# A change to a kernel

A Trainium2 kernel in raw Bass. Each change is traced through the code before it is run; then its result is given, and at the end why.

## The inputs

From the reference program:

~~~python
D_MODEL = 1024
BATCH = 1
SEQ = 256
DEPTH = 1
DEC_BATCH = 1
DEC_SEQ = 64
PAST_LEN = 128
CHUNK = 64
QBLOCK = 128
GLA_HEADS = 4
GLA_DK = D_MODEL // 8
GLA_DV = D_MODEL // 4
GLA_LOW_RANK = 16
GLA_TAU = 16.0
SB_HEADS = 16
SB_DH = D_MODEL // SB_HEADS
N_GROUPS = 4
EXPERTS_PER_GROUP = 8
N_EXPERTS = N_GROUPS * EXPERTS_PER_GROUP
TOP_K_IN_GROUP = 2
EXPERT_FF = D_MODEL // 2
DEEPNORM_ALPHA = (2.0 * DEPTH) ** 0.25
DEEPNORM_BETA = (8.0 * DEPTH) ** -0.25
LN_EPS = 1e-5
GLA_QK = GLA_HEADS * GLA_DK
GLA_V = GLA_HEADS * GLA_DV
SB_W = SB_HEADS * SB_DH
IN_SPLITS = (GLA_QK, GLA_QK, GLA_V, GLA_V, GLA_LOW_RANK, SB_W, SB_W, SB_W, D_MODEL, D_MODEL)
IN_WIDTH = sum(IN_SPLITS)
IN_OFFSETS = tuple(int(o) for o in np.cumsum(IN_SPLITS)[:-1])
kernel_name = "streaming_gla_stickbreak_hmoe"
~~~

The reference program's inputs, by name, type and shape:

~~~text
x_prompt: float32 [1, 256, 1024]
x_sample: float32 [1, 64, 1024]
cache_sb_k: float32 [1, 1, 128, 16, 64]
cache_sb_v: float32 [1, 1, 128, 16, 64]
state_gla: float32 [1, 1, 4, 128, 256]
c_prompt: float32 [1, 1024]
c_sample: float32 [1, 1024]
w_cond: float32 [1, 1024, 6144]
b_cond: float32 [1, 6144]
w_in: float32 [1, 1024, 8208]
w_gla_a2: float32 [1, 16, 512]
b_gla_a: float32 [1, 512]
gla_norm_g: float32 [1, 4, 256]
w_branch_a: float32 [1, 1024, 1024]
w_branch_b: float32 [1, 1024, 1024]
w_out: float32 [1, 1024, 1024]
ln1_g: float32 [1, 1024]
ln1_b: float32 [1, 1024]
w_group: float32 [1, 1024, 4]
b_group: float32 [1, 4]
w_router: float32 [1, 1024, 32]
b_router: float32 [1, 32]
w_exp_gate: float32 [1, 32, 1024, 512]
w_exp_up: float32 [1, 32, 1024, 512]
w_exp_down: float32 [1, 32, 512, 1024]
ln2_g: float32 [1, 1024]
ln2_b: float32 [1, 1024]
~~~

## The kernel

This version passes the check below. Parts that the changes do not touch are left out, as marked.

~~~python
from contextlib import ExitStack
import concourse.bass as bass
from concourse import mybir
F32 = mybir.dt.float32
F32R = mybir.dt.float32r
BF16 = mybir.dt.bfloat16
I32 = mybir.dt.int32
ALU = mybir.AluOpType
ACT = mybir.ActivationFunctionType
AXX = mybir.AxisListType.X
P = 128
D = 1024
KT = D // P
SEQ, DSEQ, PAST = 256, 64, 128
T = SEQ + DSEQ
TR = (128, 128, 64)
TC = (slice(0, 128), slice(128, 256), slice(256, 320))
GH, DK, DV = 4, 128, 256
SH, SD = 16, 64
RANK = 16
# ... lines 21 to 23 left out
FT = FF // P
# ... lines 25 to 30 left out
SLOTS = 64
OVER = (2 * T) // SLOTS
ROUNDS = -(-T // SLOTS) - 1
CB = 512
CW = KT * CB
DENSE_RING = 2
HI_SLOT, COND_SLOT = 2, 3
RING = 9
LAST_ORDER = (0, 2, 1)
LEVELS = 8
# ... lines 41 to 46 stand in the diff
    def chunk(matrix, col, slot=None):
        if slot is None:
            slot = sum(c[2] < DENSE_RING for c in chunks) % DENSE_RING
        chunks.append((matrix, col, slot))
    def cond(c, slot=None):
        chunk("cond", c * CB, slot)
        groups.append(("cr", c, "act", len(chunks) - 1))
        turns.append(("ct", c, "act", None))
    def turned():
        groups.extend(turns)
# ... lines 57 to 79 left out
    for name, first in (("ga", 2048), ("gta", 6160), ("gtb", 7184)):
        for i in range(KT):
            project(name, i, "in", first)
            if n % 3 == 1:
                cond(4 + n // 3, COND_SLOT)
# ... lines 85 to 90 left out
GROUPS, DENSE = projection_groups()
ND = len(DENSE)
PROJ_BANKS = 3
PROJECTIONS = [n for n, g in enumerate(GROUPS) if g[0] not in EXTRA + ("lra",)]
def group_index(name, i):
    return [g[:2] for g in GROUPS].index((name, i))
def taken_count(upto, engine):
    return sum(g[2] == engine for g in GROUPS[:upto + 1])
def build(nc, a, out):
    ctx = ExitStack()
    with ctx:
        def sb(name, shape, dt=F32, stack=ctx):
            return stack.enter_context(nc.sbuf_tensor(name, shape, dt))
        def sem(name):
            return ctx.enter_context(nc.semaphore(name))
        ident = sb("ident", [P, P])
# ... lines 107 to 122 left out
        cols = sb("cols", [P, 72])
# ... lines 124 to 128 left out
        mv = sb("mv", [P, 12, 2])
        rstd = sb("rstd", [P, 12])
# ... lines 131 to 134 left out
        w_lo = [sb(f"w_lo{i}", [P, KT, CB], F32R, s0_) for i in range(DENSE_RING)]
        w_hi = sb("w_hi", [P, KT, CB], F32R, s0_)
        s0_.close()
        ring = [sb(f"ring{i}", [P, CW]) for i in range(DENSE_RING + 1)]
# ... lines 139 to 151 left out
        s1_.close()
        mtmp = sb("mtmp", [P, 2, 512], F32, s1)
        mtmp_s = sb("mtmp_s", [DSEQ, GH, DSEQ], F32, s1)
# ... lines 155 to 158 left out
        s1_.close()
# ... lines 160 to 165 left out
        ab = [sb(f"ab{i}", [P, 512], F32, s1) for i in range(2)]
        s1_ = ExitStack()
        sp_lo = [sb(f"sp_lo{i}", [P, 512], F32R, s1_) for i in range(2)]
        s1_.close()
        sp_ = [sb(f"sp{i}", [P, 512], F32, s1) for i in range(2)]
        wgt = [sb(f"wgt{i}", [P, 512], F32, s1) for i in range(2)]
        s1_ = ExitStack()
        w_lra_lo = sb("w_lra_lo", [P, KT, RANK], F32R, s1_)
        s1_.close()
        w_lra = sb("w_lra", [P, KT, RANK], F32, s1)
        crow = sb("crow", [P, P], F32, s1)
        lraT = ab[1][0:32, 0:T]
        wa2 = sp_[1][0:32, :]
        rows = ab[0][:, 0:P]
        xt = vb
        xn = on
        ck = wgt
        ke = pd[0]
        htmp = [pd[k % 2][:, k // 2, :] for k in range(KT)]
        vtmp = [sp_[0][:, 0:T], ab[0][:, 0:T]]
        ob_hi, ob_lo = h_hi, h_lo1
        ket = la
        s1.close()
        s2 = ExitStack()
        s2_ = ExitStack()
        m_hi = sb("m_hi", [P, KT, T], F32R, s2_)
        m_lo = sb("m_lo", [P, KT, T], F32R, s2_)
        s2_.close()
# ... lines 194 to 199 left out
        cond_slot = sb("cond_slot", [P, CW], F32, s2_)
# ... lines 201 to 203 left out
        s2_.close()
        oa_lo = sb("oa_lo", [P, KT, T], F32R, s2)
        kbtok = sb("kbtok", [P, 3, D], F32, s2)
        s2.close()
# ... lines 208 to 211 left out
        s3.close()
        ring += [sb(f"ring{i}", [P, CW]) for i in range(DENSE_RING + 1, RING)]
# ... lines 214 to 241 left out
        s4.close()
        xrow = [sb(f"xrow{i}", [P, CB]) for i in range(3)]
        xg = hf[:, 1, 0:CB].rearrange("p (q c s) -> p q c s", q=4, c=2)
        gs = hf[:, 0, 0:FF]
        ystage = [sb(f"ystage{i}", [P, CB]) for i in range(3)]
        he = sb("he", [P, FT, SLOTS])
        diag = ystage[1]
        lgT = ystage[0][0:NG + E, 0:T]
        comb = [ring[3 + t // 2][:, (t % 2) * 2 * D:(t % 2 + 1) * 2 * D] for t in range(3)]
        ln2 = ring[5][:, 0:2 * D].rearrange("p (a d) -> p a d", a=2)
        ybuf = nc.dram_tensor("expert_rows", [4 * T, CB], F32, kind="Internal").ap()
        hbuf = nc.dram_tensor("expert_inputs", [2 * T, CB], F32, kind="Internal").ap()
        bank = [ctx.enter_context(nc.psum_tensor(f"bank{i}", [P, 512], F32)) for i in range(8)]
        names = """const_ready rows_in x_in lra_in misc_in vecs_in x1_in cols_t silu_ready mod_ready xn_ready xn_t xt_ready
            h_dve h_act h_pool hi_ready lo_ready lra_hi lra_lo h_moved ob_hi_ready ob_lo_ready cond_in
            proj_ready taken_act taken_dve xla_ps la_ready b_ps b_ready dec_ready exp_ready pd_ready lev_ps
            lev_taken lev_added kd_ready ke_ready ke_t ket_ready st_ps st_ready qe_ready go_ps go_ready ck_t
            ck_ready z_ready l_ready sp_ready rest_ready w_ready o_ready o_taken kb_t kb_tok on_ready on_t
            oa_ready oa_hi_ready oa_lo_ready sig_ready m_ready m_hi_ready m_lo_ready gm_t gm_added norm_ready
            norm_t hf_out gathered0 gathered1 gathered2 sidx_ready h2_dve h2_act lgt_ps lgt_ready lg_ps lg_ready ex_in ex_out rank_in rank_ps hb_t hb_ready
            flag_ready xr_ps pick_ready plan_ps plan_ready gfr_in gfr_ps gf_ready onehot_ready
            xg_t xg_ready gu_ps gs_ready hrow_ready he_t he_ready down_ps ys_ready scattered0
            scattered1 scattered2 index_ps weighted summed_pool gated_pool comb_in0 comb_in1 comb_in2 vcol_ready
            pcol_ready fin_ready stored act_chain dve_chain pool_chain gla_stored rstd_ready nrm_sum pe_passed
            pool_passed""".split()
        S = {n: sem(n) for n in names}
        chunk_in = [sem(f"chunk_in{i}") for i in range(RING)]
        class Chain:
            def __init__(self, eng, s):
                self.eng, self.s, self.n = eng, s, 0
            def add(self, ins):
                self.n += 1
                return ins.then_inc(self.s, 1)
            def done(self):
                self.eng.wait_ge(self.s, self.n)
# ... lines 277 to 289 stand in the diff
               "out": a["w_out"][0]}
        block = ctx.enter_context(nc.Block())
        @block.sync
        def _(sp):
            def expert_chunk(e, q, slot):
                s = chunk_in[slot]
                dst = ring[slot]
                if q < 2:
                    w = (a["w_exp_gate"], a["w_exp_up"])[q][0]
                    src = w[bass.ds(e, 1)].rearrange("e (p k) n -> p (e k n)", k=KT)
                    sp.dma_start(dst[:, :], src).then_inc(s, 16)
                else:
                    src = a["w_exp_down"][0][bass.ds(e, 1)].rearrange("e (p f) n -> p (e f n)", f=FT)
                    sp.dma_start(dst[:, :], src).then_inc(s, 16)
            sp.dma_start(rows[0:8, :], a["c_prompt"].rearrange("a (k p) -> (a k) p", p=P)).then_inc(S["rows_in"], 16)
# ... lines 305 to 310 stand in the diff
                    return group_index("ga", 0)
# ... lines 312 to 317 stand in the diff
                if slot == COND_SLOT and len(before) == 1:
# ... lines 319 to 326 stand in the diff
            expert_chunk(1, 2, 8)
            for q in range(3):
                sp.wait_ge(*consumed(max(n for n in range(ND) if DENSE[n][2] == q) if q < DENSE_RING else ND - 1))
                expert_chunk(0, q, q)
            sp.wait_ge(S["stored"], 32)
            sp.wait_ge(*consumed(ND - 1))
            expert_chunk(1, 0, 6)
            sp.wait_ge(S["gm_t"], 6)
            expert_chunk(2, 1, 4)
            expert_chunk(2, 2, 5)
            sp.wait_ge(S["hb_t"], 6)
            expert_chunk(2, 0, 3)
            with sp.Fori(0, E // 3 - 1) as it:
                for r in range(3):
                    for q in range(3):
                        sp.wait_ge(S[USED[q]], it * 3 + (r + 1))
                        expert_chunk(it * 3 + (3 + r), q, base(r) + q)
            for e in (30, 31):
                for q in range(3):
                    sp.wait_ge(S[USED[q]], e - 2)
                    expert_chunk(e, q, base(e) + q)
            sp.wait_ge(S["plan_ready"], 1)
            n_over = sp.value_load(plan_i[0:1, 2 * OVER:2 * OVER + 1], min_val=0, max_val=OVER)
            with sp.If(n_over > 0):
                with sp.Fori(0, n_over) as i:
                    e = sp.value_load(plan_i[0:1, bass.ds(i, 1)], min_val=0, max_val=E - 1)
                    for q in range(3):
                        sp.wait_ge(S[USED[q]], i + E)
                        expert_chunk(e, q, q)
                sp.nop()
            with sp.Else():
                sp.nop()
        @block.gpsimd
        def _(pool):
# ... lines 361 to 365 left out
            ch.add(pool.memset(ident[:, :], 0.0))
            ch.add(pool.memset(eps_col[:, :], EPS))
            ch.add(pool.memset(lraT, 1.0))
            ch.add(pool.memset(mv[:, :, :], 1.0))
            ch.add(pool.memset(silu_c[:, :, :], 0.0))
            select(ident[:, :], [[-1, P]], 0, 1, 1.0, ALU.not_equal)
            ch.done()
            pool.nop().then_inc(S["const_ready"], 1)
# ... lines 374 to 395 left out
            def iota(dst, width, pattern, base, cm):
# ... lines 397 to 399 left out
                ch.add(pool.tensor_copy(dst, iota_i[:, 0:width]))
# ... lines 401 to 407 left out
            ch.add(pool.memset(vb[DSEQ:P, 2, :], 0.0))
# ... lines 409 to 422 left out
            pool.nop().then_inc(S["const_ready"], 1)
            def rest(upto):
                while rests[0] < min(upto, len(PROJECTIONS)):
                    n = rests[0]
                    slot, c = DENSE[GROUPS[PROJECTIONS[n]][3]][2], slice((n % 4) * P, (n % 4 + 1) * P)
                    raw = ring[slot][:, :].rearrange("p (k n) -> p k n", k=KT)
                    pool.wait_ge(S["hi_ready"], n + 1)
                    pool.tensor_tensor(w_lo[slot][:, :, c], raw[:, :, c], w_hi[:, :, c].bitcast(F32), ALU.subtract)\
# ... lines 431 to 434 left out
            pool.tensor_tensor(w_lra_lo[:, :, :], w_lra[:, :, :], w_lra_hi[:, :, :].bitcast(F32), ALU.subtract)\
                .then_inc(S["lra_lo"], 1)
            for k in range(1, KT, 2):
                pool.wait_ge(S["h_act"], k // 2 + 1)
                pool.tensor_tensor(h_lo1[:, k, :], htmp[k], h_hi[:, k, :].bitcast(F32), ALU.subtract)\
# ... lines 440 to 455 left out
            pool.dma_start(x1[:, 0:2, :], a["x_prompt"][0].rearrange("(t p) d -> p t d", p=P)).then_inc(S["x1_in"], 16)
            pool.dma_start(x1[0:64, 2, :], a["x_sample"][0]).then_inc(S["x1_in"], 16)
            rest(PROJECTIONS.index(group_index("ba", 0)) + 3)
            pool.dma_start(w_route[:, :, 0:NG], a["w_group"][0].rearrange("(k p) n -> p k n", p=P)).then_inc(S["x1_in"], 16)
            pool.dma_start(w_route[:, :, NG:NG + E], a["w_router"][0].rearrange("(k p) n -> p k n", p=P)).then_inc(S["x1_in"], 16)
            rest(PROJECTIONS.index(group_index("ba", 0)) + 4)
            pool.dma_start(b_route[0:NG, :], a["b_group"].rearrange("a n -> n a")).then_inc(S["x1_in"], 16)
            pool.dma_start(b_route[NG:NG + E, :], a["b_router"].rearrange("a n -> n a")).then_inc(S["x1_in"], 16)
            rest(PROJECTIONS.index(group_index("out", 0)))
            pool.dma_start(ln1[:, 0, :], a["ln1_g"][0].partition_broadcast(P)).then_inc(S["vecs_in"], 16)
            pool.dma_start(ln1[:, 1, :], a["ln1_b"][0].partition_broadcast(P)).then_inc(S["vecs_in"], 16)
            rest(len(PROJECTIONS))
            def gather(n, r, b, before):
                pool.wait_ge(S["sidx_ready"], n + 1)
                if before:
# ... lines 471 to 501 left out
            pool.dma_start(ln2[:, 0, :], a["ln2_g"][0].partition_broadcast(P)).then_inc(S["vecs_in"], 16)
            pool.dma_start(ln2[:, 1, :], a["ln2_b"][0].partition_broadcast(P)).then_inc(S["vecs_in"], 16)
# ... lines 504 to 521 left out
                    .then_inc(S[f"comb_in{t}"], 16)
            pool.wait_ge(S["weighted"], 3)
            y1 = comb[1][:, 0:D]
            pool.tensor_tensor(y1, y1, comb[1][:, D:2 * D], ALU.add).then_inc(S["summed_pool"], 1)
            pool.wait_ge(S["summed_pool"], 1)
            pool.tensor_tensor(y1, y1, gf_rows[:, 0, :], ALU.mult).then_inc(S["gated_pool"], 1)
        @block.scalar
        def _(act):
            ch = Chain(act, S["act_chain"])
            X = nc.scalar
# ... lines 532 to 538 stand in the diff
            X.activation(silu_c[:, :, 0:2], bank[7][:, 0:16].rearrange("p (g k) -> p k g", g=2), ACT.Silu).then_inc(S["silu_ready"], 1)
            g = [0]
            def take(name, i):
                n = g[0]
                assert GROUPS[n][:2] == (name, i)
                src = bank[n % PROJ_BANKS]
                act.wait_ge(S["proj_ready"], n + 1)
                if name == "cr":
                    ins = X.activation(crow[:, :], src[:, 0:P], ACT.Copy)
                elif name == "ct":
                    ins = X.activation(mod[:, 4 * i:4 * i + 4, :], src[:, 0:P].rearrange("p (m c) -> p m c", c=32)[:, :, 0:2],
                                       ACT.Copy)
                elif name == "lra":
                    ins = X.activation(lraT[0:RANK, :], src[0:RANK, 0:T], ACT.Copy)
                elif name == "qa":
                    ins = X.activation(qa[:, i, :], src[:, 0:T], ACT.Copy, scale=DK ** -0.5)
                elif name == "qb":
                    ins = X.activation(qb[:, i, :], src[:, 0:T], ACT.Copy, scale=SD ** -0.5)
                elif name == "ka":
                    ins = X.activation(ka[:, i, :], src[:, 0:T], ACT.Copy)
                elif name == "kb":
                    ins = X.activation(kb[:, i, 0:T], src[:, 0:T], ACT.Copy)
                elif name in ("va", "vb"):
                    ins = X.activation(vtmp[i % 2], src[:, 0:T], ACT.Copy)
                elif name in ("vat", "vbt"):
                    dst = va if name == "vat" else vb
                    X.activation(dst[:, 0:2, i * P:i * P + P], src[:, 0:2 * P].rearrange("p (t d) -> p t d", t=2), ACT.Copy)
                    ins = X.activation(dst[0:64, 2, i * P:i * P + P], src[0:64, 2 * P:3 * P], ACT.Copy)
                else:
                    dst = {"ga": ga, "gta": gta, "gtb": gtb}[name]
                    ins = X.activation(dst[:, i, :], src[:, 0:T], ACT.Copy)
                ins.then_inc(S["taken_act"], 1)
# ... lines 571 to 573 left out
            def extras():
                while GROUPS[g[0]][0] in EXTRA:
                    take(*GROUPS[g[0]][:2])
            def deviation(i0, n):
                X.activation(rstd[:, i0:i0 + n], mv[:, i0:i0 + n, 1], ACT.Sqrt, bias=eps_col[:, 0:1])\
                    .then_inc(S["rstd_ready"], 1)
            act.wait_ge(S["nrm_sum"], 1)
            deviation(0, 3)
            def take_cond(order):
                for c in order:
# ... lines 584 to 590 stand in the diff
                    ch.add(X.activation(htmp[k][:, c], htmp[k][:, c], ACT.Identity, bias=mod[:, k, g_:g_ + 1],
                                        scale=mod[:, KT + k, g_:g_ + 1]))
                ch.done()
                X.activation(h_hi[:, k, :], htmp[k], ACT.Copy).then_inc(S["h_act"], 1)
            act.wait_ge(S["xt_ready"], 10)
            act.wait_ge(S["mod_ready"], 1)
            modulate(1)
            modulate(3)
            take_cond(COND_ORDER[2:4])
            act.wait_ge(S["mod_ready"], 2)
            modulate(5)
            modulate(7)
            act.dma_start(s0[:, :, :], a["state_gla"][0, 0].rearrange("h k v -> k h v")).then_inc(S["misc_in"], 16)
            def high(n):
                if n >= len(PROJECTIONS):
                    return
                i = GROUPS[PROJECTIONS[n]][3]
                c = slice((n % 4) * P, (n % 4 + 1) * P)
                act.wait_ge(*arrived(i))
                if n >= 4:
                    act.wait_ge(S["proj_ready"], PROJECTIONS[n - 4] + 1)
                raw = ring[DENSE[i][2]][:, :].rearrange("p (k n) -> p k n", k=KT)
                X.activation(w_hi[:, :, c], raw[:, :, c], ACT.Copy).then_inc(S["hi_ready"], 1)
            for n in range(3):
                high(n)
            act.dma_start(cv[:, :], a["cache_sb_v"][0, 0].rearrange("s h d -> s (h d)")).then_inc(S["misc_in"], 16)
            act.dma_start(ck[0][:, :], a["cache_sb_k"][0, 0].rearrange("s h d -> s (h d)")[:, 0:512]).then_inc(S["misc_in"], 16)
            act.dma_start(ck[1][:, :], a["cache_sb_k"][0, 0].rearrange("s h d -> s (h d)")[:, 512:D]).then_inc(S["misc_in"], 16)
# ... lines 619 to 641 left out
            for i, (name, j) in enumerate(second):
# ... lines 643 to 646 left out
                if i == 19:
                    act.wait_ge(S["lev_ps"], LEVELS + 1)
                    for h in range(GH):
                        X.activation(pd[0][:, h, 0:SEQ], bt[:, h, 0:SEQ], ACT.Exp, scale=-1.0, bias=bt[:, h, SEQ - 1:SEQ])
                        X.activation(pd[0][:, h, SEQ:T], bt[:, h, SEQ:T], ACT.Exp, scale=-1.0, bias=bt[:, h, T - 1:T])
                        last = X.activation(pd[1][:, h, 0:DSEQ], bt[:, h, SEQ:T], ACT.Exp)
# ... lines 653 to 660 left out
            for p in range(2):
                act.wait_ge(S["st_ready"], p + 3)
                act.dma_start(out["gla_state_sample"][0, 0].rearrange("h k v -> k h v")[:, 2 * p:2 * p + 2, :],
                              ab[p][:, :].rearrange("p (h v) -> p h v", h=2)).then_inc(S["gla_stored"], 16)
            act.wait_ge(S["nrm_sum"], 2)
            deviation(0, 12)
            def soft(h):
                b = ab[h % 2]
# ... lines 669 to 694 left out
            assert GROUPS[g[0]][0] == "bb"
            first = PROJECTIONS.index(g[0])
            act.wait_ge(S["proj_ready"], g[0])
            for j in range(KT):
                act.wait_ge(S["o_taken"], j + 1)
                X.activation(ob_hi[:, j, :], obT[:, j, :], ACT.Copy).then_inc(S["ob_hi_ready"], 1)
# ... lines 701 to 706 left out
            for j in range(KT):
# ... lines 708 to 710 left out
                X.activation(oa_hi[:, j, :], ga[:, j, :], ACT.Copy).then_inc(S["oa_hi_ready"], 1)
# ... lines 712 to 714 left out
            for j in range(KT):
# ... lines 716 to 719 left out
                X.activation(m_hi[:, j, :], gta[:, j, :], ACT.Copy).then_inc(S["m_hi_ready"], 1)
# ... lines 721 to 731 left out
            def modulated_rows(n):
                t, c = divmod(n, 2)
                act.wait_ge(S["hb_t"], n + 1)
                dst = hf[0:TR[t], t, :].rearrange("r (b p q) -> r p b q", b=2, q=4)[:, 64 * c:64 * c + 64]
                X.activation(dst, bank[5 + n % 3][0:TR[t], :].rearrange("r (p b q) -> r p b q", b=2, q=4), ACT.Copy)\
# ... lines 737 to 758 left out
            def rows_out(n, b, before):
                act.wait_ge(S["down_ps"], n + 1)
                if before is not None:
                    act.wait_ge(S[f"scattered{b}"], before * 16)
                X.activation(ystage[b][:, :], bank[3][:, :], ACT.Copy).then_inc(S["ys_ready"], 1)
            def step(n, b, before):
                silu(n)
                rows_out(n, b, before)
# ... lines 767 to 785 left out
            for t in range(3):
                m = TR[t]
                act.wait_ge(S[f"comb_in{t}"], 16)
                for k in range(2 if t == 1 else 1):
                    y = comb[t][0:m, k * D:k * D + D]
                    X.activation(y, y, ACT.Copy, scale=wts[0:m, k, t:t + 1]).then_inc(S["weighted"], 1)
# ... lines 792 to 794 left out
            for i, t in enumerate(LAST_ORDER):
                act.wait_ge(S["fin_ready"], i + 1)
                dst = out["y_prompt"][0][t * P:t * P + P, :] if t < 2 else out["y_sample"][0]
                act.dma_start(dst, x1[0:TR[t], t, :]).then_inc(S["stored"], 16)
            act.wait_ge(S["stored"], 16 * 5)
        @block.tensor
        def _(pe):
            mm = nc.tensor.matmul
            cur = [0]
            def chunk():
                while DENSE[cur[0]][0] != "cond":
                    cur[0] += 1
                i = cur[0]
                pe.wait_ge(*arrived(i))
                cur[0] += 1
# ... lines 810 to 815 stand in the diff
                n = g[0]
                if n >= PROJ_BANKS:
                    who = GROUPS[n - PROJ_BANKS][2]
                    pe.wait_ge(S["taken_act" if who == "act" else "taken_dve"], taken_count(n - PROJ_BANKS, who))
                return bank[n % PROJ_BANKS]
            def close(ins):
                g[0] += 1
                ins.then_inc(S["proj_ready"], 1)
            def cond_rows():
                w = chunk()
                b = free_bank()
                for k in range(KT):
                    for m in range(4):
                        last = mm(b[32 * m:32 * m + 32, 0:P], silu_c[:, k, :], w[:, k, m * P:m * P + P], start=(k == 0),
                                  stop=(k == KT - 1), skip_group_check=True)
                close(last)
            def cond_turn():
# ... lines 833 to 839 stand in the diff
                    {"cr": cond_rows, "ct": cond_turn}.get(name, lambda: value_turn(name, i))()
            def value_turn(name, i):
                pe.wait_ge(S["taken_act"], taken_count(group_index(name[:2], i), "act"))
                b = free_bank()
                for t in range(3):
                    last = nc.tensor.transpose(b[0:TR[t], t * P:t * P + P], vtmp[i % 2][:, TC[t]], ident[:, :])
                close(last)
            pe.wait_ge(S["silu_ready"], 1)
            cond_rows()
            cond_turn()
            pe.wait_ge(S["xn_ready"], 3)
# ... lines 851 to 862 stand in the diff
                cond_turn()
            def three(b, c, hi, lo, x_hi, x_lo, first=False):
                for k in range(KT):
                    if first:
                        pe.wait_ge(S["h_pool" if k % 2 else "h_dve"], k // 2 + 1)
                    mm(b, hi[:, k, c], x_hi[:, k, :], start=(k == 0), stop=False)
                    mm(b, hi[:, k, c], x_lo[:, k, :], start=False, stop=False)
                    last = mm(b, lo[:, k, c], x_hi[:, k, :], start=False, stop=(k == KT - 1))
                return last
            def feat(x_hi, x_lo):
# ... lines 873 to 875 left out
                close(three(b[:, 0:T], slice((n % 4) * P, (n % 4 + 1) * P), w_hi, w_lo[DENSE[GROUPS[g[0]][3]][2]], x_hi, x_lo))
            pe.wait_ge(S["lra_lo"], 1)
            b = free_bank()
            close(three(b[0:RANK, 0:T], slice(0, RANK), w_lra_hi, w_lra_lo, h_hi, h_lo1, first=True))
# ... lines 880 to 882 left out
            pe.wait_ge(S["const_ready"], 2)
# ... lines 884 to 892 left out
            for h in range(GH):
                b = bank[3 + h]
                hs = slice(h * DK, h * DK + DK)
# ... lines 896 to 930 left out
            for t in range(3):
                n = TR[t]
                for h in range(GH):
                    last = nc.tensor.transpose(bank[3 + t][0:n, h * P:h * P + P], ke[:, h, TC[t]], ident[:, :])
                last.then_inc(S["ke_t"], 1)
            pe.wait_ge(S["misc_in"], 64)
            for j in range(KT):
                last = nc.tensor.transpose(bank[6 + j // 4][:, (j % 4) * P:(j % 4 + 1) * P],
                                           ck[j // 4][:, (j % 4) * P:(j % 4 + 1) * P], ident[:, :])
# ... lines 940 to 942 left out
            for p in range(2):
                b = bank[6 + p]
                for h in (2 * p, 2 * p + 1):
                    c = slice((h % 2) * DV, (h % 2 + 1) * DV)
                    hv = slice(h * DV, h * DV + DV)
# ... lines 948 to 950 left out
            for p in range(2):
                b = bank[3 + p]
                for h in (2 * p, 2 * p + 1):
                    c = slice((h % 2) * DV, (h % 2 + 1) * DV)
# ... lines 955 to 958 left out
            for n in range(6):
# ... lines 960 to 967 left out
                for h in (2 * p, 2 * p + 1):
                    c = slice((h % 2) * DV, (h % 2 + 1) * DV)
                    hv = slice(h * DV, h * DV + DV)
# ... lines 971 to 975 left out
                    else:
                        mm(b[0:64, c], acc[0:64, 2, h, 0:64], va[0:64, 2, hv], start=True, stop=False)
                        last = mm(b[0:64, c], pd[1][:, h, 0:DSEQ], s0[:, h, :], start=False, stop=True)
                last.then_inc(S["go_ps"], 1)
            def scores(j):
                heads = [(bank[4 + h % 4], slice(64 * (h % 2), 64 * (h % 2) + 64)) for h in (2 * j, 2 * j + 1)]
# ... lines 982 to 1005 left out
            def attend(j):
                b = bank[3]
                heads = [(slice(64 * (h % 2), 64 * (h % 2) + 64), slice(h * SD, h * SD + SD), wgt[h % 2])
# ... lines 1009 to 1037 left out
            def turn_keys(n):
# ... lines 1039 to 1044 left out
                for j in range(4):
                    last = nc.tensor.transpose(b[0:TR[t], j * P:j * P + P], kb[:, 4 * c + j, TC[t]], ident[:, :])
# ... lines 1047 to 1050 left out
            for i in range(KT):
# ... lines 1052 to 1068 left out
                for t in range(3):
                    n = TR[t]
                    last = nc.tensor.transpose(bank[3 + i % 2][:, TC[t]], on[0:n, t, i * P:i * P + P], ident[0:n, 0:n])
# ... lines 1072 to 1079 left out
            for n in range(6):
# ... lines 1081 to 1085 left out
                for j in range(4):
                    last = nc.tensor.transpose(b[0:TR[t], j * P:j * P + P], gmT[:, 4 * c + j, TC[t]], ident[:, :])
                last.then_inc(S["gm_t"], 1)
            def turn_modulated(n):
# ... lines 1090 to 1093 left out
                for j in range(4):
                    last = nc.tensor.transpose(b[0:TR[t], j * P:j * P + P], h2T[:, 4 * c + j, TC[t]], ident[:, :])
                last.then_inc(S["hb_t"], 1)
            def turn_norm(t):
# ... lines 1098 to 1101 left out
                for c in range(2):
                    for j in range(4):
                        k = 4 * c + j
                        last = nc.tensor.transpose(bank[NORM_BANKS[t][c]][:, j * P:j * P + m],
                                                   x2n[0:m, t, k * P:k * P + P], ident[0:m, 0:m])
# ... lines 1107 to 1112 left out
            pe.wait_ge(S["x1_in"], 96)
# ... lines 1114 to 1127 left out
            for t in range(3):
                nc.tensor.transpose(bank[1][0:TR[t], 40 * t:40 * t + NG + E], lgT[:, TC[t]], ident[0:NG + E, 0:NG + E])\
# ... lines 1130 to 1152 left out
            def turn_rows(n, b, uses):
# ... lines 1154 to 1157 left out
                for q in range(4):
                    last = nc.tensor.transpose(bank[2][:, q * P:q * P + P], quarters[:, q, :], ident[:, :])
                last.then_inc(S["xg_t"], 1)
            def gate_up(n, s, turn):
                pe.wait_ge(S["xg_ready"], n + 1)
                pe.wait_ge(chunk_in[s], turn(s))
                pe.wait_ge(chunk_in[s + 1], turn(s + 1))
                for k in range(KT):
                    for q in range(2):
                        last = mm(bank[1][64 * q:64 * q + 64, :], xg[:, k % 4, k // 4, :],
                                  ring[s + q][:, k * FF:k * FF + FF], start=(k == 0), stop=(k == KT - 1),
                                  skip_group_check=True)
                last.then_inc(S["gu_ps"], 1)
            def turn_hidden(n):
# ... lines 1172 to 1175 left out
                for f in range(FT):
                    last = nc.tensor.transpose(bank[6][:, f * SLOTS:(f + 1) * SLOTS], quarters[:, f, :],
                                               ident[0:SLOTS, 0:SLOTS])
                last.then_inc(S["he_t"], 1)
            def down(n, s, turn):
                pe.wait_ge(S["he_ready"], n + 1)
                pe.wait_ge(chunk_in[s + 2], turn(s + 2))
                if not isinstance(n, int) or n:
                    pe.wait_ge(S["ys_ready"], n)
                for f in range(FT):
                    for c in range(2):
                        last = mm(bank[3][64 * c:64 * c + 64, :], he[:, f, :],
                                  ring[s + 2][:, f * D + c * CB:f * D + c * CB + CB], start=(f == 0),
# ... lines 1189 to 1228 left out
        @block.vector
        def _(dve):
            V = nc.vector
            ch = Chain(dve, S["dve_chain"])
            def tile_stats(i0, src, n):
                for c in range(2):
                    ch.add(V.bn_stats(stats[0:n, i0, 6 * c:6 * c + 6], src[:, c * 512:c * 512 + 512]))
                ch.done()
                return V.bn_aggr(mv[0:n, i0, :], stats[0:n, i0, :])
            def reciprocal(n, i0, count):
                r, q, h = (a_[:, i0:i0 + count] for a_ in (rstd, newton, half_var))
                dve.wait_ge(S["rstd_ready"], n)
                ch.add(V.tensor_scalar(h, mv[:, i0:i0 + count, 1], EPS, -0.5, ALU.add, ALU.mult))
                ch.add(V.reciprocal(r, r))
                ch.done()
                if count == 1:
                    ch.add(V.tensor_scalar(q, r, r, h, ALU.mult, ALU.mult))
                else:
                    ch.add(V.tensor_tensor(q, r, r, ALU.mult))
                    ch.done()
                    ch.add(V.tensor_tensor(q, q, h, ALU.mult))
                ch.done()
                ch.add(V.scalar_tensor_tensor(out=r, in0=q, scalar=1.5, in1=r, op0=ALU.add, op1=ALU.mult))
                ch.done()
            dve.wait_ge(S["const_ready"], 1)
            dve.wait_ge(S["x_in"], 32)
            for t in range(3):
# ... lines 1256 to 1262 stand in the diff
                V.tensor_scalar(xn[0:n, t, :], xt[0:n, t, :], mv[0:n, t, 0:1], rstd[0:n, t:t + 1], ALU.subtract,
                                ALU.mult).then_inc(S["xn_ready"], 1)
            def take_mod(first, n):
                ch.done()
                for g_ in range(2):
                    ch.add(V.tensor_tensor(mod[:, first:first + n, g_], mod[:, first:first + n, g_],
                                           cols[:, 16 + first:16 + first + n], ALU.add))
                ch.done()
                V.tensor_scalar(mod[:, 32:40, :], mod[:, 32:40, :], 1.0, None, ALU.add).then_inc(S["mod_ready"], 1)
            for i in range(4):
                dve.wait_ge(S["xn_t"], i + 1)
                for r in range(2):
                    V.tensor_copy(pd[r][:, i, 0:SEQ], bank[3 + i][:, r * SEQ:r * SEQ + SEQ]).then_inc(S["xt_ready"], 1)
            dve.wait_ge(S["xn_t"], 5)
            for r in range(2):
                V.tensor_copy(pd[r][:, :, SEQ:T], bank[7][:, r * SEQ:r * SEQ + SEQ].rearrange("p (i c) -> p i c", i=4))\
                    .then_inc(S["xt_ready"], 1)
            dve.wait_ge(S["xt_ready"], 10)
            for j in range(2):
                dve.wait_ge(S["taken_act"], taken_count(group_index("ct", 2 + j), "act"))
                ch.done()
                for first in (4 * j, KT + 4 * j):
                    ch.add(V.tensor_tensor(mod[:, first:first + 4, :], mod[:, first:first + 4, :],
                                           cols[:, 16 + first:20 + first].unsqueeze(2).to_broadcast([P, 4, 2]), ALU.add))
                ch.done()
                first = KT + 4 * j
                V.tensor_scalar(mod[:, first:first + 4, :], mod[:, first:first + 4, :], 1.0, None, ALU.add)\
                    .then_inc(S["mod_ready"], 1)
                dve.wait_ge(S["mod_ready"], j + 1)
                for k in (4 * j, 4 * j + 2):
                    for g_, c in ((0, slice(0, SEQ)), (1, slice(SEQ, T))):
# ... lines 1294 to 1298 left out
                    V.tensor_tensor(h_lo1[:, k, :], htmp[k], h_hi[:, k, :].bitcast(F32), ALU.subtract)\
                        .then_inc(S["h_dve"], 1)
            for t in range(3):
                n = TR[t]
                dve.wait_ge(S["exp_ready"], t + 1)
                V.scalar_tensor_tensor(out=la[0:n, t, :], in0=bank[3 + t][0:n, :], scalar=0.0, in1=la[0:n, t, :],
                                       op0=ALU.min, op1=ALU.subtract).then_inc(S["la_ready"], 1)
# ... lines 1306 to 1316 left out
            def log_decay(n):
# ... lines 1318 to 1321 left out
                V.tensor_tensor(dl, mid.to_broadcast(list(bl.shape)), bl, ALU.subtract)
                V.tensor_tensor(dr, br, mid.to_broadcast(list(br.shape)), ALU.subtract).then_inc(S["dec_ready"], 1)
# ... lines 1324 to 1328 left out
            def masked(n):
# ... lines 1330 to 1336 left out
                for t in range(2):
                    dst = acc[:, t, :, :] if n == 0 else mtmp[:, t, :].rearrange("p (h t) -> p h t", h=GH)
                    last = V.tensor_tensor(dst, bank[3 + t][:, :].rearrange("p (h t) -> p h t", h=GH),
                                           mask.to_broadcast([P, GH, P]), ALU.mult)
                if n < 7:
                    dst = acc[0:64, 2, :, 0:64] if n == 0 else mtmp_s[:, :, :]
                    last = V.tensor_tensor(dst, bank[5][0:64, 0:256].rearrange("p (h t) -> p h t", h=GH),
                                           levels[0:64, n, 0:64].unsqueeze(1).to_broadcast([64, GH, 64]), ALU.mult)
                last.then_inc(S["lev_taken"], 1)
            dve.wait_ge(S["const_ready"], 2)
# ... lines 1347 to 1360 left out
            ch.add(V.tensor_copy(total[:, :], pd[1][:, :, DSEQ - 1]))
            ch.done()
            V.tensor_tensor(pd[1][:, :, 0:DSEQ], pd[1][:, :, 0:DSEQ], qa[:, :, SEQ:T], ALU.mult).then_inc(S["qe_ready"], 1)
# ... lines 1364 to 1372 left out
            for p in range(2):
                dve.wait_ge(S["st_ps"], 3 + p)
                for h in (2 * p, 2 * p + 1):
                    last = V.scalar_tensor_tensor(out=ab[p][:, (h % 2) * DV:(h % 2 + 1) * DV], in0=s0[:, h, :], scalar=total[:, h:h + 1],
                                                  in1=bank[3 + p][:, (h % 2) * DV:(h % 2 + 1) * DV], op0=ALU.mult, op1=ALU.add)
                last.then_inc(S["st_ready"], 1)
            for n in range(6):
# ... lines 1380 to 1383 left out
                for h in range(2):
                    ins = V.bn_stats(stats[0:m, 4 * t + 2 * p + h, 0:6], bank[5 + n % 3][0:m, h * DV:h * DV + DV])
                ins.then_inc(S["go_ready"], 1)
# ... lines 1387 to 1391 left out
            for i in range(12):
                m = TR[i // 4]
                ch.add(V.bn_aggr(mv[0:m, i, :], stats[0:m, i, 0:6]))
            ch.done()
            ch.add(V.tensor_tensor(mv[:, :, 0], mv[:, :, 0], mv[:, :, 0], ALU.mult))
            ch.done()
            V.tensor_tensor(mv[:, :, 1], mv[:, :, 1], mv[:, :, 0], ALU.add).then_inc(S["nrm_sum"], 1)
            def soft_sum(h):
# ... lines 1400 to 1402 left out
                sp, hi = sp_[h % 2][:, :], sp_hi[h % 2][:, :]
                ch.add(V.scalar_tensor_tensor(out=sp, in0=bank[4 + h % 4][:, :], scalar=0.0, in1=ab[h % 2][:, :],
                                              op0=ALU.max, op1=ALU.add))
                ch.done()
                ch.add(V.tensor_copy(hi, sp))
                ch.done()
                V.tensor_tensor(sp_lo[h % 2][:, :], sp, hi.bitcast(F32), ALU.subtract).then_inc(S["sp_ready"], 1)
# ... lines 1410 to 1414 left out
            for i in range(SH + 2):
                if i < SH:
                    soft_sum(i)
                if i == 2:
                    reciprocal(2, 0, 12)
                    for n in range(12):
# ... lines 1421 to 1423 left out
                        last = V.tensor_scalar(v, v, rstd[0:m, n:n + 1], None, ALU.mult)
# ... lines 1425 to 1432 left out
            for j in range(KT):
                dve.wait_ge(S["ob_hi_ready"], j + 1)
                V.tensor_tensor(ob_lo[:, j, :], obT[:, j, :], ob_hi[:, j, :].bitcast(F32), ALU.subtract)\
# ... lines 1436 to 1443 left out
            def diagonals(n):
                g_, c = divmod(n, 2)
                V.tensor_tensor(diag[:, :].rearrange("p (j i) -> p j i", j=4), ident[:, :].unsqueeze(1).to_broadcast([P, 4, P]),
                                mod[:, 40 + 4 * c:44 + 4 * c, g_].unsqueeze(2).to_broadcast([P, 4, P]), ALU.mult)\
                    .then_inc(S["gfr_in"], 1)
            def oa_rest(j):
                dve.wait_ge(S["oa_hi_ready"], j + 1)
                V.tensor_tensor(oa_lo[:, j, :], ga[:, j, :], oa_hi[:, j, :].bitcast(F32), ALU.subtract)\
                    .then_inc(S["oa_lo_ready"], 1)
            def m_rest(j):
                dve.wait_ge(S["m_hi_ready"], j + 1)
                V.tensor_tensor(m_lo[:, j, :], gta[:, j, :], m_hi[:, j, :].bitcast(F32), ALU.subtract)\
# ... lines 1456 to 1463 left out
            for j in range(KT):
# ... lines 1465 to 1473 left out
                V.scalar_tensor_tensor(out=ga[:, j, :], in0=bank[3 + j % 2][:, 0:T], scalar=cols[:, 64 + j:65 + j],
# ... lines 1475 to 1480 left out
            for j in range(KT):
                n = g0 + KT + j
                dve.wait_ge(S["proj_ready"], n + 1)
                ins = V.tensor_tensor(gta[:, j, :], bank[n % PROJ_BANKS][:, 0:T], gta[:, j, :], ALU.mult)
                ins.then_inc(S["taken_dve"], 1)
# ... lines 1486 to 1490 left out
            dve.wait_ge(S["mod_ready"], 3)
            for j in range(KT):
                n = g0 + 2 * KT + j
                src = bank[n % PROJ_BANKS]
                dve.wait_ge(S["proj_ready"], n + 1)
                V.tensor_scalar(gmT[:, j, 0:SEQ], src[:, 0:SEQ], mod[:, 16 + j, 0:1], None, ALU.mult)
                V.tensor_scalar(gmT[:, j, SEQ:T], src[:, SEQ:T], mod[:, 16 + j, 1:2], None, ALU.mult)\
                    .then_inc(S["taken_dve"], 1)
            dve.wait_ge(S["x1_in"], 96)
# ... lines 1500 to 1509 left out
            def affine(t, n, vec):
                m = TR[t]
                v = x1[0:m, t, :]
                ch.add(V.scalar_tensor_tensor(out=v, in0=v, scalar=mv[0:m, t, 0:1], in1=vec[0:m, 0, :],
                                              op0=ALU.subtract, op1=ALU.mult))
                reciprocal(n, t, 1)
                return V.scalar_tensor_tensor(out=v, in0=v, scalar=rstd[0:m, t:t + 1], in1=vec[0:m, 1, :],
# ... lines 1517 to 1521 left out
            def normed(t, n):
                m = TR[t]
                reciprocal(n, 3 + t, 1)
                V.tensor_scalar(x2n[0:m, t, :], x1[0:m, t, :], mv[0:m, 3 + t, 0:1], rstd[0:m, 3 + t:4 + t],
                                ALU.subtract, ALU.mult).then_inc(S["norm_ready"], 1)
            residual(0)
            residual(1)
            dve.wait_ge(S["vecs_in"], 32)
# ... lines 1530 to 1549 left out
            def op(ins):
                ch.add(ins)
# ... lines 1552 to 1562 left out
            V.tensor_tensor(r4[0][:, :, :], gl, wide(r1[:, 0, :], NG), ALU.subtract).then_inc(S["ex_in"], 1)
            op(V.tensor_scalar(r4[2][:, :, :], r4[3][:, :, :], 1.0, -NEG, ALU.subtract, ALU.mult))
# ... lines 1565 to 1573 left out
            V.tensor_tensor(r1[:, 4, :], r1[:, 2, :], r1[:, 1, :], ALU.subtract).then_inc(S["ex_in"], 1)
# ... lines 1575 to 1593 left out
            def one_hots(n, e, shift):
# ... lines 1595 to 1598 left out
                src = pos[:, :, bass.ds(e, 1)].rearrange("p t e -> p (t e)")
                if shift is None:
                    V.tensor_copy(pcol[:, :], src).then_inc(S["pcol_ready"], 1)
                else:
                    V.tensor_scalar(pcol[:, :], src, shift, None, ALU.subtract).then_inc(S["pcol_ready"], 1)
# ... lines 1604 to 1678 left out
            dve.wait_ge(S["vecs_in"], 64)
            for i, t in enumerate(LAST_ORDER):
                affine(t, 9 + i, ln2).then_inc(S["fin_ready"], 1)
_INS = ['x_prompt', 'x_sample', 'cache_sb_k', 'cache_sb_v', 'state_gla', 'c_prompt', 'c_sample', 'w_cond', 'b_cond',
        'w_in', 'w_gla_a2', 'b_gla_a', 'gla_norm_g', 'w_branch_a', 'w_branch_b', 'w_out', 'ln1_g', 'ln1_b', 'w_group',
        'b_group', 'w_router', 'b_router', 'w_exp_gate', 'w_exp_up', 'w_exp_down', 'ln2_g', 'ln2_b']
_OUTS = [("y_prompt", (1, SEQ, D)), ("y_sample", (1, DSEQ, D)), ("sb_k_prompt", (1, 1, SEQ, SH, SD)),
         ("sb_v_prompt", (1, 1, SEQ, SH, SD)), ("gla_state_prompt", (1, 1, GH, DK, DV)),
         ("sb_k_sample", (1, 1, DSEQ, SH, SD)), ("sb_v_sample", (1, 1, DSEQ, SH, SD)),
# ... lines 1688 to 1703 left out
~~~

## The check

Each version is built for the chip and then run in the instruction-level simulator with its race detector on. The run must end, and the outputs must be finite and agree with the reference within bounds. A version can fail by a data race, a semaphore race, a deadlock, NaN or inf, wrong values, a read of memory that it has not written, or a refusal by the build. The simulator fills memory that was never written with NaN and refuses most reads of bytes that still belong to an earlier tile.

## Change 1, to the kernel above

~~~diff
--- before.py
+++ after.py
@@ -41,6 +41,7 @@
 NORM_BANKS = ((3, 4), (1, 2), (3, 4))
 NORM_ORDER = (0, 1, 3, 2, 4, 5)
 COND_ORDER = (0, 2, 1, 3)
+IN_PARTS = 8
 EXTRA = ("cr", "ct", "vat", "vbt")
 def projection_groups():
     groups, chunks, turns = [], [], []
@@ -277,13 +278,17 @@
         def consumed(i):
             return S["proj_ready"], max(n for n, g in enumerate(GROUPS) if g[3] == i) + 1
         USED = ("gu_ps", "gu_ps", "down_ps")
+        def loads(slot, upto):
+            return sum(IN_PARTS if c[0] == "in" else 1 for c in DENSE[:upto] if c[2] == slot)
+        def spread(block):
+            return block.rearrange("r (i e) -> r e i", i=IN_PARTS)
         def arrived(i):
             slot = DENSE[i][2]
-            return (S["cond_in"] if slot == COND_SLOT else chunk_in[slot]), 16 * sum(c[2] == slot for c in DENSE[:i + 1])
+            return (S["cond_in"] if slot == COND_SLOT else chunk_in[slot]), 16 * loads(slot, i + 1)
         def base(e):
             return 3 * (-e % 3)
         def expert_use(s, turn):
-            before = sum(c[2] == s for c in DENSE) if s <= HI_SLOT else 0
+            before = loads(s, ND) if s <= HI_SLOT else 0
             return 16 * (before + turn + 1)
         USES = [len(range(b, E, 3)) for b in range(3)]
         SRC = {"cond": a["w_cond"][0], "in": a["w_in"][0], "ba": a["w_branch_a"][0], "bb": a["w_branch_b"][0],
@@ -305,6 +310,11 @@
             sp.dma_start(rows[8:16, :], a["c_sample"].rearrange("a (k p) -> (a k) p", p=P)).then_inc(S["rows_in"], 16)
             sp.dma_start(rows[16:64, :], a["b_cond"].rearrange("a (k p) -> (a k) p", p=P)).then_inc(S["rows_in"], 16)
             sp.dma_start(rows[64:72, :], a["gla_norm_g"].rearrange("a h (j p) -> (a h j) p", p=P)).then_inc(S["rows_in"], 16)
+            def rows_apart(dst, c0, c1, signal):
+                src = SRC["in"].rearrange("(k i e) n -> i e k n", k=KT, i=IN_PARTS)
+                dst = dst.rearrange("(e i) k n -> i e k n", i=IN_PARTS)
+                for i in range(IN_PARTS):
+                    sp.dma_start(dst[i], src[i][:, :, c0:c1]).then_inc(signal, 16)
             def freed(i):
                 before = [n for n in range(i) if DENSE[n][2] == DENSE[i][2]]
                 if DENSE[i][2] == COND_SLOT and len(before) == 1:
@@ -312,6 +322,8 @@
                 return consumed(before[-1])[1] if before else 0
             for i in sorted(range(ND), key=freed):
                 name, c0, slot = DENSE[i]
+                if i == 4:
+                    rows_apart(w_lra[:, :, :], 3072, 3088, S["lra_in"])
                 before = [n for n in range(i) if DENSE[n][2] == slot]
                 if before:
                     sp.wait_ge(*consumed(before[-1]))
@@ -319,8 +331,11 @@
                     sp.wait_ge(S["go_ps"], 6)
                     sp.wait_ge(S["st_ready"], 4)
                 src = SRC[name].rearrange("(k p) n -> p k n", p=P)[:, :, c0:c0 + CB]
-                dst = cond_slot if slot == COND_SLOT else ring[slot]
-                sp.dma_start(dst[:, :].rearrange("p (k n) -> p k n", k=KT), src).then_inc(arrived(i)[0], 16)
+                dst = (cond_slot if slot == COND_SLOT else ring[slot])[:, :].rearrange("p (k n) -> p k n", k=KT)
+                if name == "in":
+                    rows_apart(dst, c0, c0 + CB, arrived(i)[0])
+                else:
+                    sp.dma_start(dst, src).then_inc(arrived(i)[0], 16)
             sp.wait_ge(S["proj_ready"], group_index("bb", KT - 1) + 1)
             sp.wait_ge(S["on_t"], KT)
             expert_chunk(1, 1, 7)
@@ -532,7 +547,6 @@
             act.dma_start(xt[:, 0:2, :], a["x_prompt"][0].rearrange("(t p) d -> p t d", p=P)).then_inc(S["x_in"], 16)
             act.dma_start(xt[0:64, 2, :], a["x_sample"][0]).then_inc(S["x_in"], 16)
             act.wait_ge(S["const_ready"], 1)
-            act.dma_start(w_lra[:, :, :], a["w_in"][0].rearrange("(k p) n -> p k n", p=P)[:, :, 3072:3088]).then_inc(S["lra_in"], 16)
             act.dma_start(wa2[0:RANK, :], a["w_gla_a2"][0]).then_inc(S["lra_in"], 16)
             act.dma_start(wa2[RANK:RANK + 1, :], a["b_gla_a"]).then_inc(S["lra_in"], 16)
             act.wait_ge(S["cols_t"], 1)
@@ -584,7 +598,7 @@
                     take("cr", c)
                     take("ct", c)
             take_cond(COND_ORDER[0:2])
-            act.wait_ge(S["lra_in"], 48)
+            act.wait_ge(S["lra_in"], 16 * IN_PARTS + 32)
             X.activation(w_lra_hi[:, :, :], w_lra[:, :, :], ACT.Copy).then_inc(S["lra_hi"], 1)
             def modulate(k):
                 for g_, c in ((0, slice(0, SEQ)), (1, slice(SEQ, T))):
@@ -810,6 +824,7 @@
                 return (cond_slot if DENSE[i][2] == COND_SLOT else ring[DENSE[i][2]])[:, :].rearrange("p (k n) -> p k n", k=KT)
             pe.wait_ge(S["const_ready"], 1)
             pe.wait_ge(S["rows_in"], 64)
+            nc.tensor.transpose(bank[7][:, 72:144], spread(rows[0:72, :]), ident[0:72, 0:72])
             nc.tensor.transpose(bank[7][:, 0:72], rows[0:72, :], ident[0:72, 0:72]).then_inc(S["cols_t"], 1)
             g = [0]
             def free_bank():
@@ -833,7 +848,7 @@
                 n = max(i for i in range(g[0]) if GROUPS[i][0] == "cr")
                 pe.wait_ge(S["taken_act"], taken_count(n, "act"))
                 b = free_bank()
-                close(nc.tensor.transpose(b[:, 0:P], crow[:, :], ident[:, :]))
+                close(nc.tensor.transpose(b[:, 0:P], spread(crow[:, :]) if GROUPS[n][1] < 4 else crow[:, :], ident[:, :]))
             def extras():
                 while GROUPS[g[0]][0] in EXTRA:
                     name, i = GROUPS[g[0]][:2]
@@ -851,12 +866,12 @@
             for k in range(KT):
                 for t in range(2):
                     c = (k % 2) * SEQ + t * P
-                    last = nc.tensor.transpose(bank[3 + k // 2][:, c:c + P], xn[:, t, k * P:k * P + P], ident[:, :])
+                    last = nc.tensor.transpose(bank[3 + k // 2][:, c:c + P], spread(xn[:, t, k * P:k * P + P]), ident[:, :])
                 if k % 2:
                     last.then_inc(S["xn_t"], 1)
             for k in range(KT):
                 c = (k % 2) * SEQ + (k // 2) * DSEQ
-                last = nc.tensor.transpose(bank[7][:, c:c + DSEQ], xn[0:DSEQ, 2, k * P:k * P + P], ident[0:DSEQ, 0:DSEQ])
+                last = nc.tensor.transpose(bank[7][:, c:c + DSEQ], spread(xn[0:DSEQ, 2, k * P:k * P + P]), ident[0:DSEQ, 0:DSEQ])
             last.then_inc(S["xn_t"], 1)
             for c in COND_ORDER[1:]:
                 cond_rows()
@@ -1256,7 +1271,9 @@
                 last = tile_stats(t, xt[0:TR[t], t, :], TR[t])
             last.then_inc(S["nrm_sum"], 1)
             dve.wait_ge(S["silu_ready"], 1)
-            ch.add(V.tensor_copy(cols[:, :], bank[7][:, 0:72]))
+            for c in (slice(0, 16), slice(32, 72)):
+                ch.add(V.tensor_copy(cols[:, c], bank[7][:, c]))
+            ch.add(V.tensor_copy(cols[:, 16:32], bank[7][:, 88:104]))
             reciprocal(1, 0, 3)
             for t in range(3):
                 n = TR[t]
~~~

### Trace

**Step 1. The hunks.**
- Constant: `IN_PARTS = 8`.
- Helpers: `loads` counts 8 DMAs for an "in" chunk and 1 otherwise. `spread` views columns as `r e i`. `arrived` and `expert_use` take their totals from `loads` (chunk_in, cond_in).
- Sync: `rows_apart` is defined, and at `i == 4` it loads `w_lra` onto `lra_in`.
- Sync: "in" chunks go through `rows_apart`; others keep one DMA.
- Scalar: its `w_lra` DMA is removed, and the `lra_in` wait goes from 48 to `16 * IN_PARTS + 32`.
- Tensor: an extra transpose into bank 7, columns 72:144; spread views in `cond_turn` for chunks below 4, and in the `xn` transposes.
- Vector: `cols` is filled by three copies instead of one.

**Step 2. Does the weight order match the activation order?** The source is `"(k i e) n -> i e k n"` with k=8, i=8, hence e=16: row k*128 + i*16 + e. The destination `"(e i) k n -> i e k n"` is partition e*8 + i. Partition 0 therefore gets row k*128; partition 1 gets k*128+16; partition 8 gets k*128+1; partition 127 (e=15, i=7) gets k*128+127. `spread` maps column i*16+e to position e*8+i, and the transpose turns that position into a partition. Column 16 lands on partition 1 and column 127 on 127. Both sides carry the same permutation, so the contraction over partitions is the same sum.

**Step 3. Is every operand that meets h permuted?** `xn[:, t, ...]` and `xn[0:DSEQ, 2, ...]` are both spread, so `htmp` is permuted for all 320 columns. Modulation reads `mod[:, k, ...]` and `mod[:, KT + k, ...]`, blocks 0 to 15. Those come from cond chunks 0 to 3, four blocks each, and `GROUPS[n][1] < 4` selects exactly those. Later chunks are `cond(4 + n // 3, ...)`, at least 4, and stay plain, which suits `mod[:, 16 + j, ...]` applied to output features. `n` is the newest "cr" group, and `crow` is a single buffer, so the view belongs to the row block being turned. The bias for blocks 0 to 15 is `cols[:, 16:32]`, from bank columns 88:104 = 72+16 to 72+32, the spread rows. Columns 32:72 (remaining bias, norm gain) come from the plain transpose. `silu_c` reads plain columns 0:16 and meets `cond` weights still loaded with `(k p)`. All consistent.

**Step 4. Does the low-rank weight follow too?** `w_lra` goes through the same function with columns 3072:3088, and `three(... w_lra_hi, w_lra_lo, h_hi, h_lo1 ...)` contracts it with permuted h. The high and low splits are elementwise on partitions, so they keep the order. The "ba", "bb" and "out" chunks keep the plain path and meet unpermuted activations.

**Step 5. Does any count let a reader pass early?** An "in" chunk adds 8*16 = 128. `arrived(i)` is 16 times the loads through i, a full total. In slot 0, one cond load followed by the first "in" load gives 16, then 144. A next load in that slot is issued only after `sp.wait_ge(*consumed(before[-1]))`, and consumption itself followed the previous full arrival, so no later increment can stand in for a missing one. `expert_use` starts from `loads(s, ND)`, the same count, for slots 0 to 2. For `lra_in` the sum is 8*16 from sync plus 2*16 from scalar: 160, and the scalar wait is 128+32 = 160. The Trainium skill's DMA page says only the full count means landed; each printed wait is full.

**Step 6. Can sync reach the `w_lra` load in time?** Scalar waits on `lra_in` after two cond chunks. The lines filling `DENSE` before the projections are partly left out, so the slots of chunks 0 to 3 are not shown. `freed` singles out the second use of COND_SLOT, which suggests that its first use is early. The load is issued before the `before` wait of entry 4, so entry 4's own reuse wait cannot hold it. Entries sorted earlier have smaller `freed` values, meaning proj groups of early chunks. With one early chunk per slot these are all zero. No printed line closes a cycle.

**Step 7. Is dropping the `const_ready` wait before that load a race?** Before that signal the pool writes `ident`, `eps_col`, `lraT` (in `ab[1]`), `mv` and `silu_c`; none is `w_lra`. `w_lra_lo` shares its bytes, since `s1_` closes before `w_lra` is allocated, but the pool writes it in place after reading the full weight, later than `lra_hi`. Scalar's remaining `lra_in` DMAs write `wa2`, in `sp_[1]`. Closed.

**Step 8. Bank 7.** The new transpose writes columns 72:144 and the old one 0:72, carrying `cols_t`. Matmuls complete in program order by the skill's TensorE page, so the signal covers both. A transpose's clearing of written bits leaves data alone, so nothing there is lost. Scalar reads after `cols_t`, and vector after `silu_ready`, so these two do not collide. The later `xn` transposes into bank 7 wait for `xn_ready` 3. The three `cols` copies are in `ch`, and `reciprocal(1, 0, 3)` calls `ch.done()` before any `xn` is made, so the reads are finished. The copies cover 0:16, 16:32 and 32:72: all 72 columns.

**Step 9. Are the new operands legal?** `spread` keeps dim 0 as rows with step one row, and steps [1,16] and [16,8] inside the partition; the SBUF page's compute rule is met. Its shape is three-dimensional with 128 elements against a 2-D output. Whether `transpose` insists on two dims is not stated; this is the residual risk. `rows_apart` has destination dim 0 stepping 8 partitions, 16 of them, with k and n inside the row, so the DMA rule that later dims must not step partitions holds. Sixteen on the slowest dim gives all 16 engines, with 128 runs per DMA, 2 KiB each for an "in" chunk, far below the descriptor limit. Both sides are `[16, 8, 512]` for an "in" chunk.

**Step 10. Weighing.** No order, count or value fault follows from the printed lines. The riskiest new accesses are the three-dimensional transpose input and the strided-partition DMA. The first is covered by dim 0 staying a row step in `spread`, the second by `dst[i]` keeping partitions in dim 0. The permutation closes on weights, activations, modulation and bias. The forecast is a pass, with a builder refusal as the main alternative.

Verdict before the run: it passes the check (chance of passing: 77 in 100).

### Result

The version was refused by the build.

~~~text
AssertionError: Cannot rearrange SBTensorHandle or PSumTensorHandle across different partitions
  line 1718, in kernel: build(nc, args, outs)
  line 297, in build: @block.sync
  line 326, in _: rows_apart(w_lra[:, :, :], 3072, 3088, S["lra_in"])
  line 315, in rows_apart: dst = dst.rearrange("(e i) k n -> i e k n", i=IN_PARTS)
~~~

## Trying a fix

The message says that an on-chip tensor cannot be rearranged across different partitions. It arises at line 315, `dst = dst.rearrange("(e i) k n -> i e k n", i=IN_PARTS)`, reached from the `w_lra` call at line 326. `dst` has 128 partitions in dim 0; the added pattern splits them into e=16 and i=8 and moves `i` in front, which would leave partitions in two dims. The later selection `dst[i]` comes too late, because the whole view is refused first. The "in" chunks use the same helper and would meet the same refusal. A repair must pick partitions i, i+8, ..., i+120 directly from dim 0, 16 of them, with k and n untouched. Mending the helper serves both callers and keeps the order that `spread` matches; `spread` only splits columns.

~~~diff
--- before.py
+++ after.py
@@ -313,7 +313,6 @@
             def rows_apart(dst, c0, c1, signal):
                 src = SRC["in"].rearrange("(k i e) n -> i e k n", k=KT, i=IN_PARTS)
-                dst = dst.rearrange("(e i) k n -> i e k n", i=IN_PARTS)
                 for i in range(IN_PARTS):
-                    sp.dma_start(dst[i], src[i][:, :, c0:c1]).then_inc(signal, 16)
+                    sp.dma_start(dst[i:P:IN_PARTS, :, :], src[i][:, :, c0:c1]).then_inc(signal, 16)
             def freed(i):
                 before = [n for n in range(i) if DENSE[n][2] == DENSE[i][2]]
~~~

The slice `i:P:IN_PARTS` gives 16 partitions for each i from 0 to 7, so both sides are `[16, 8, 512]`, or `[16, 8, 16]` for `w_lra`. The union covers all 128 partitions once, and every semaphore total stays as it was. The new risk is a refusal of a stepped slice in dim 0. The first fault may also have hidden a refusal of the three-dimensional `spread` operands in `transpose`. Both look less likely than a pass. Chance of passing: 77 in 100.

The patched version was refused by the build.

~~~text
AssertionError: matmul: the stationary operand (lhsT) lowers to [[512, 72], [1, 16], [16, 8]], which must be a [K, M] pattern with exactly one free dimension (got 3 dims including the partition dim); slice or rearrange lhsT so its free dims merge (the compiler back end: "RHS AP can only have one free dimension")
  line 1717, in kernel: build(nc, args, outs)
  line 813, in build: @block.tensor
  line 826, in _: nc.tensor.transpose(bank[7][:, 72:144], spread(rows[0:72, :]), ident[0:72, 0:72])
~~~

### A second try, on top of the first

The first try cured its fault: the sync block now builds, and a second fault that the first one hid shows. Line 826 hands `spread(rows[0:72, :])` to `transpose`, where it is the stationary operand. It lowers to `[[512, 72], [1, 16], [16, 8]]`: 72 partitions, then two free dims, steps 1 and 16, which cannot merge, while only one is allowed. The `spread` added by the change causes this, and the same slip stands in `cond_turn` and both `xn` transposes. A repair must keep the order e*8+i but lay it out in memory first. The scalar copy into `crow` and the vector write of `xn` can store permuted. For the rows, scalar can fill the still idle `crow`, with a semaphore that holds the tensor engine until that copy is done. All four transposes then read plain columns.

~~~diff
--- before.py
+++ after.py
@@ -265,5 +265,5 @@
             scattered1 scattered2 index_ps weighted summed_pool gated_pool comb_in0 comb_in1 comb_in2 vcol_ready
             pcol_ready fin_ready stored act_chain dve_chain pool_chain gla_stored rstd_ready nrm_sum pe_passed
-            pool_passed""".split()
+            pool_passed rows_spread""".split()
         S = {n: sem(n) for n in names}
         chunk_in = [sem(f"chunk_in{i}") for i in range(RING)]
@@ -282,5 +282,7 @@
             return sum(IN_PARTS if c[0] == "in" else 1 for c in DENSE[:upto] if c[2] == slot)
         def spread(block):
-            return block.rearrange("r (i e) -> r e i", i=IN_PARTS)
+            return block.rearrange("r (e i) -> r i e", i=IN_PARTS)
+        def parted(block):
+            return block.rearrange("r (i e) -> r i e", i=IN_PARTS)
         def arrived(i):
             slot = DENSE[i][2]
@@ -549,4 +551,6 @@
             act.dma_start(wa2[0:RANK, :], a["w_gla_a2"][0]).then_inc(S["lra_in"], 16)
             act.dma_start(wa2[RANK:RANK + 1, :], a["b_gla_a"]).then_inc(S["lra_in"], 16)
+            act.wait_ge(S["rows_in"], 64)
+            X.activation(spread(crow[0:72, :]), parted(rows[0:72, :]), ACT.Copy).then_inc(S["rows_spread"], 1)
             act.wait_ge(S["cols_t"], 1)
             X.activation(silu_c[:, :, 0:2], bank[7][:, 0:16].rearrange("p (g k) -> p k g", g=2), ACT.Silu).then_inc(S["silu_ready"], 1)
@@ -558,5 +562,8 @@
                 act.wait_ge(S["proj_ready"], n + 1)
                 if name == "cr":
-                    ins = X.activation(crow[:, :], src[:, 0:P], ACT.Copy)
+                    if i < 4:
+                        ins = X.activation(spread(crow[:, :]), parted(src[:, 0:P]), ACT.Copy)
+                    else:
+                        ins = X.activation(crow[:, :], src[:, 0:P], ACT.Copy)
                 elif name == "ct":
                     ins = X.activation(mod[:, 4 * i:4 * i + 4, :], src[:, 0:P].rearrange("p (m c) -> p m c", c=32)[:, :, 0:2],
@@ -824,5 +831,6 @@
             pe.wait_ge(S["const_ready"], 1)
             pe.wait_ge(S["rows_in"], 64)
-            nc.tensor.transpose(bank[7][:, 72:144], spread(rows[0:72, :]), ident[0:72, 0:72])
+            pe.wait_ge(S["rows_spread"], 1)
+            nc.tensor.transpose(bank[7][:, 72:144], crow[0:72, :], ident[0:72, 0:72])
             nc.tensor.transpose(bank[7][:, 0:72], rows[0:72, :], ident[0:72, 0:72]).then_inc(S["cols_t"], 1)
             g = [0]
@@ -848,5 +856,5 @@
                 pe.wait_ge(S["taken_act"], taken_count(n, "act"))
                 b = free_bank()
-                close(nc.tensor.transpose(b[:, 0:P], spread(crow[:, :]) if GROUPS[n][1] < 4 else crow[:, :], ident[:, :]))
+                close(nc.tensor.transpose(b[:, 0:P], crow[:, :], ident[:, :]))
             def extras():
                 while GROUPS[g[0]][0] in EXTRA:
@@ -866,10 +874,10 @@
                 for t in range(2):
                     c = (k % 2) * SEQ + t * P
-                    last = nc.tensor.transpose(bank[3 + k // 2][:, c:c + P], spread(xn[:, t, k * P:k * P + P]), ident[:, :])
+                    last = nc.tensor.transpose(bank[3 + k // 2][:, c:c + P], xn[:, t, k * P:k * P + P], ident[:, :])
                 if k % 2:
                     last.then_inc(S["xn_t"], 1)
             for k in range(KT):
                 c = (k % 2) * SEQ + (k // 2) * DSEQ
-                last = nc.tensor.transpose(bank[7][:, c:c + DSEQ], spread(xn[0:DSEQ, 2, k * P:k * P + P]), ident[0:DSEQ, 0:DSEQ])
+                last = nc.tensor.transpose(bank[7][:, c:c + DSEQ], xn[0:DSEQ, 2, k * P:k * P + P], ident[0:DSEQ, 0:DSEQ])
             last.then_inc(S["xn_t"], 1)
             for c in COND_ORDER[1:]:
@@ -1277,6 +1285,8 @@
             for t in range(3):
                 n = TR[t]
-                V.tensor_scalar(xn[0:n, t, :], xt[0:n, t, :], mv[0:n, t, 0:1], rstd[0:n, t:t + 1], ALU.subtract,
-                                ALU.mult).then_inc(S["xn_ready"], 1)
+                for k in range(KT):
+                    last = V.tensor_scalar(spread(xn[0:n, t, k * P:k * P + P]), parted(xt[0:n, t, k * P:k * P + P]),
+                                           mv[0:n, t, 0:1], rstd[0:n, t:t + 1], ALU.subtract, ALU.mult)
+                last.then_inc(S["xn_ready"], 1)
             def take_mod(first, n):
                 ch.done()
~~~

Every transpose now gets one free dim, and column i*16+e is stored at e*8+i, so the permutation is unchanged. The first real write of `crow` follows the `cols_t` wait, after the tensor engine has read the copied rows. `xn_ready` still reaches 3, each time from the last of eight writes. New risks are the extra semaphore, the `[n, 8, 16]` views with differing steps, and a fault the build refusals still hide, such as a race in left-out lines. Chance of passing: 80 in 100.

The patched version passed the check.

The run confirms that the stepped slice `dst[i:P:IN_PARTS, :, :]` and the permuted writes build and give the right values; the patched version was not run on a chip. The patch cures both faults and keeps the eight loads and their order. It gives up some simplicity: one scalar copy, with its own wait on `rows_in`, and one tensor wait on `rows_spread` are added before the bias transpose, and three `xn` writes become 24.

## Why change 1 failed

Two rules decide the case, and both come from the builder's messages. An SBUF or PSUM handle may not be rearranged across partitions, as the pattern here does by splitting the partition axis and moving one part in front, even if a later index would leave a single partition axis. The Trainium skill's DMA page describes a neighbouring case, a view such as `(k p) f -> p k f`, which builds and mis-addresses; here the view itself is refused.

The second rule belongs to the matmul: outside `perf_mode=DoubleRow`, the stationary operand may have one free dimension only, after the free dims that can merge have merged, and the input of `transpose` is that operand. Splitting the columns and swapping the parts leaves two that cannot merge. The message attributes this limit to the compiler back end. Writes by the scalar and vector engines may carry such a view, as the passing run shows.

Before the change, the destination views split only the row inside a partition, as in `"p (k n) -> p k n"`, and the inputs of the transposes in `cond_turn` and of the two `xn` transposes were plain column slices. The fourth transpose with a spread input, of `rows[0:72, :]`, is new in the change.

On a chip. The build refuses this version, so no program exists and nothing reaches a chip.

The trace in hindsight. Step 9 missed the first refusal. It judged `rows_apart` by its final operand, "destination dim 0 stepping 8 partitions, 16 of them, with k and n inside the row". That describes `dst[i]`, and the view built before it was not examined. Step 10 repeated this: "`dst[i]` keeping partitions in dim 0".

Step 2 had already computed partition e*8 + i and used it only for values. Comparing the two rearranges would have shown the difference: `spread` leaves its row axis r whole, while the destination pattern splits the axis that holds the partitions. The source side, over `SRC["in"]`, is DRAM and has no such axis.

Step 9 did place the residual risk on the transpose input, and the second run bore that out. It framed the question as a three-dimensional shape "against a 2-D output", however, and did not ask which operand of the matmul the input becomes. Step 10 then called that access covered "by dim 0 staying a row step in `spread`", a rule about partitions that says nothing of how many free dimensions the operand may have.

To carry over. When a change rearranges an SBUF or PSUM handle, check every intermediate view, not only the operand finally passed: a pattern that splits the partition axis and reorders its parts is refused here, while a stepped slice such as `dst[i:P:IN_PARTS, :, :]` names the same partitions and passes as the destination of a DMA. Check also the role of each operand: a transpose input is stationary and may have only one free dimension, so a permutation of its columns that needs two free dimensions cannot be passed as a view. The passing version lays it out in memory first.
